# A change to a kernel

A Trainium2 kernel in Tile. Each change is traced through the code before it is run; then its result is given, and at the end why.

## The inputs

From the reference program:

~~~python
D_MODEL = 1024
BATCH = 1
SEQ = 256
DEPTH = 2
HEAD_DIM = 64
ATTN_HEADS = 8
ATTN_WIDTH = ATTN_HEADS * HEAD_DIM
GLA_HEADS = 4
GLA_DK = 64
GLA_DV = 128
GLA_K_WIDTH = GLA_HEADS * GLA_DK
GLA_V_WIDTH = GLA_HEADS * GLA_DV
GLA_GATE_RANK = 16
GLA_TAU = 16.0
GLA_CHUNK = 64
MIX_WIDTH = ATTN_WIDTH + GLA_V_WIDTH
IN_WIDTH = 3 * ATTN_WIDTH + 2 * GLA_K_WIDTH + 2 * GLA_V_WIDTH + GLA_GATE_RANK
D_FF = -(-8 * D_MODEL // (3 * 256)) * 256
ROPE_THETA = 500000.0
ROPE_DIM = HEAD_DIM // 4
DILATED_PATTERNS = ((128, 1), (512, 4), (2048, 16))
N_PATTERNS = len(DILATED_PATTERNS)
N_KEYS = DILATED_PATTERNS[0][0] // DILATED_PATTERNS[0][1] + 1
Q_BLOCK = 128
RMS_EPS = 1e-6
F32 = jnp.float32
DEPTH_2 = 1
N_HEADS_FOX = 8
N_HEADS_MOBA = 8
FOX_WIDTH = N_HEADS_FOX * HEAD_DIM
MOBA_WIDTH = N_HEADS_MOBA * HEAD_DIM
MIX_WIDTH_2 = FOX_WIDTH + MOBA_WIDTH
IN_WIDTH_2 = 3 * FOX_WIDTH + 3 * MOBA_WIDTH + N_HEADS_FOX
MOBA_BLOCK = 256
MOBA_TOPK = 3
MOBA_Q_CHUNK = 64
TOP_K = 4
def setup_inputs(seed=0):
    out = dict(first_inputs(seed))
    for name, value in second_inputs(seed + 1).items():
        if name != "x":
            out[name + "_2"] = value
    return out
def setup_inputs(seed=0):
    import zlib
    import numpy as np
    out = dict(_drawn_inputs(seed))
    spreads = {}
    factors = {'b_ada_2': 4.525,
     'g_pre_mix_2': 6.004,
     'g_post_mix_2': 5.861,
     'b_forget_2': 8.0,
     'rel_bias_2': 3.91,
     'g_pre_ffn_2': 2.726,
     'g_post_ffn_2': 8.0,
     'b_router_2': 6.478,
     'b_gate_up_2': 8.0,
     'b_down_2': 52.876}
    for name, (base, spread) in spreads.items():
        noise = np.random.default_rng([zlib.crc32(name.encode()), seed]).standard_normal(out[name].shape)
        drawn = base * np.exp(spread * noise) if base else spread * noise
        out[name] = jnp.asarray(drawn.astype(out[name].dtype))
    for name, factor in factors.items():
        out[name] = (out[name] * factor).astype(out[name].dtype)
    return out
~~~

## The kernel

This version passes the check below. Parts that the changes do not touch are left out, as marked.

~~~python
import math
from contextlib import ExitStack, contextmanager
import numpy as np
import concourse.bass as bass
import concourse.tile as tile
from concourse import mybir
F32 = mybir.dt.float32
BF16 = mybir.dt.bfloat16
F32R = mybir.dt.float32r
I32 = mybir.dt.int32
U32 = mybir.dt.uint32
AF = mybir.ActivationFunctionType
ALU = mybir.AluOpType
AX = mybir.AxisListType
PSUM = bass.MemoryType.PSUM
DRAM = bass.MemoryType.DRAM
P = 128
T = 256
D = 1024
KC = D // P
DFF = 2816
NF = DFF // P
NE = 32
NEG = -1e30
# ... lines 25 to 30 stand in the diff
NREG = 4
C_ROPE = 0
C_DIL = C_ROPE + 32
C_CAU = C_DIL + T
NCST = C_CAU + T
C_IOTA = P
def constants():
    c = np.zeros((P, NCST), np.float32)
    p = np.arange(P)
    half = 8
    inv = (np.float32(500000.0) ** (-(np.arange(half, dtype=np.float32) * np.float32(2.0)) / np.float32(16))).astype(np.float32)
    for t in range(2):
        ang = (p + P * t).astype(np.float32)[:, None] * inv[None, :]
        c[:, C_ROPE + 16 * t: C_ROPE + 16 * t + 8] = np.cos(ang)
        c[:, C_ROPE + 16 * t + 8: C_ROPE + 16 * t + 16] = np.sin(ang)
    dist = P + p[:, None] - np.arange(T)[None, :]
    mult = ((dist >= 0) & (dist <= 128)).astype(np.int64)
    mult += (dist >= 0) & (dist % 4 == 0)
    mult += (dist >= 0) & (dist % 16 == 0)
    c[:, C_DIL:C_DIL + T] = np.where(mult > 0, np.log(np.maximum(mult, 1)), NEG)
    c[:, C_CAU:C_CAU + T] = np.where(dist >= 0, 0.0, NEG)
    u = p[:, None]
    t = p[None, :]
    msk = np.zeros((P, P + 7 * 64), np.float32)
    msk[p, p] = 1
    lev = np.zeros((P, 9 * P), np.float32)
    lev[:, :P] = u > t
    lev[:, 8 * P:] = u <= t
    for i, n in enumerate(LEVELS):
        base = t // n * n
        mid = base + n // 2
        right = (t >= mid) & (u >= mid) & (u <= t)
        left = (t < mid) & (u > t) & (u < mid)
        lev[:, (1 + i) * P:(2 + i) * P] = right | left
        same = (u // n) == (t // n)
        right = (t % n >= n // 2)[0]
        msk[:, P + i * 64:P + (i + 1) * 64] = (same & (u % n < n // 2))[:, right]
    idio = np.zeros((P, 2 * P), np.float32)
    idio[p, p] = 1.0
    idio[:, C_IOTA:] = np.arange(1, P + 1)[None, :]
    d = np.arange(T)
    f = np.maximum(d, 1).astype(np.float32)
    large = 16 + (np.log(f / np.float32(16)) / np.float32(math.log(128 / 16)) * np.float32(16)).astype(np.int32)
    bucket = np.where(d < 16, d, np.minimum(large, 31))
    oh = np.zeros((P, 384), np.float32)
# ... lines 76 to 81 left out
def kernel_body(ctx, tc, I, out, stop=None, dbg=None):
    nc = tc.nc
    V, S, G, TE = nc.vector, nc.scalar, nc.gpsimd, nc.tensor
    cpool = ctx.enter_context(tc.tile_pool(name="cpool", bufs=1))
    xpool = ctx.enter_context(tc.tile_pool(name="xpool", bufs=1))
# ... lines 87 to 89 left out
    psum = dense.enter_context(tc.tile_pool(name="psum", bufs=8, space=PSUM, reuse_waits="tile"))
    dram = ctx.enter_context(tc.tile_pool(name="dram", bufs=1, space=DRAM))
    uid = [0]
    order = {}
    def nm(s):
        uid[0] += 1
        return f"{s}_{uid[0]}"
    def ps():
        return psum.tile([P, 512], F32, tag="ps", name=nm("ps"))
# ... lines 99 to 106 left out
    ident = idio[:, :P]
    mhalf = cpool.tile([P, 4], F32, name="mhalf")
    G.memset(mhalf, -0.5)
# ... lines 110 to 116 left out
    lastd = dram.tile([1, D], F32, name="lastd")
    homed = dram.tile([2, P, D], F32, name="homed")
    cumd = dram.tile([8, T], F32, name="cumd")
    def rstd_from(ss, width):
# ... lines 121 to 123 left out
        G.tensor_tensor(out=r[:, :n], in0=r[:, :n], in1=mhalf[:, :n], op=ALU.pow)
        return r
    def square_sum(src, dst, scale=1.0):
        S.activation(jpool.tile([P, 512], BF16, tag="junk", name=nm("junk"))[:, :src.shape[1]], src, AF.Square, scale=scale, accum_out=dst)
    def rstd_row(halves, junk=None):
        ss, r = small(2, "ss"), small(4, "rstd")
        for i, a in enumerate(halves):
            if junk is None:
                square_sum(a, ss[:, i:i + 1], 1.0 / 32.0)
            else:
                S.activation(junk(), a, AF.Square, scale=1.0 / 32.0, accum_out=ss[:, i:i + 1])
        G.tensor_scalar(out=r[:, :1], in0=ss[:, 0:1], scalar1=ss[:, 1:2], scalar2=EPS, op0=ALU.add, op1=ALU.add)
        G.tensor_tensor(out=r[:, :1], in0=r[:, :1], in1=mhalf[:, :1], op=ALU.pow)
        return r
    def gain(row, queue=nc.scalar):
        g = npool.tile([P, D], F32, tag="gain", name=nm("gain"), bufs=3)
        queue.dma_start(g, row.partition_broadcast(P))
        return g
    def halves(a):
        return [a[:, i * 512:(i + 1) * 512] for i in range(2)]
    def normed(t, gn, dst=None, shift=None):
        xn = dst if dst is not None else npool.tile([P, D], F32, tag="xn", name=nm("xn"), bufs=3)
        if shift is not None:
            for a, b, g in zip(halves(xn), halves(h[:, t, :]), halves(gn)):
                V.tensor_tensor(out=a, in0=b, in1=g, op=ALU.mult)
        if gn is first_gain:
# ... lines 150 to 152 left out
        else:
            r = rstd_row(halves(h[:, t, :]))
        for i, a in enumerate(halves(xn)):
            if shift is not None:
                V.scalar_tensor_tensor(a, a, r[:, 0:1], halves(shift)[i], ALU.mult, ALU.add)
            else:
                order[V] = V.scalar_tensor_tensor(a, halves(h[:, t, :])[i], r[:, 0:1], halves(gn)[i], ALU.mult, ALU.mult)
        return xn
    class Split:
# ... lines 162 to 167 left out
        def fill(self, src, groups, tok):
            for i, g in enumerate(groups):
                q = ps()
                for j in range(4):
                    TE.transpose(q[:, j * P:(j + 1) * P], src[:, (4 * i + j) * P:(4 * i + j + 1) * P], ident)
                qv = q.rearrange("p (a b) -> p a b", a=4)
                hv = self.hi[g][:, :, tok]
                order[S] = S.copy(hv, qv)
                order[V] = V.tensor_tensor(out=self.lo[g][:, :, tok], in0=qv, in1=hv.bitcast(F32), op=ALU.subtract)
    def two(a):
        return [a[:, 0:4, :], a[:, 4:8, :]]
    def toks(t):
        return slice(t * P, (t + 1) * P)
    def post_norm(t, banks, gp):
        r = rstd_row(banks)
        mg = npool.tile([P, D], F32, tag="xn", name=nm("mg"), bufs=3)
        for a, b, g in zip(halves(mg), banks, halves(gp)):
            V.tensor_tensor(out=a, in0=b, in1=g, op=ALU.mult)
        for a, b in zip(halves(h[:, t, :]), halves(mg)):
            V.scalar_tensor_tensor(a, b, r[:, 0:1], a, ALU.mult, ALU.add)
    class Piece:
        def __init__(self, raw, store=None):
            self.raw, self.store, self.w = raw, store, None
        def split(self):
            if self.w is None:
                if self.store is not None:
# ... lines 194 to 205 left out
    def mm3(o, ah, al, bh, bl, first, last):
        TE.matmul(o, lhsT=ah, rhs=bh, start=first, stop=False)
        TE.matmul(o, lhsT=al, rhs=bh, start=False, stop=False)
        order[TE] = TE.matmul(o, lhsT=ah, rhs=bl, start=False, stop=last)
# ... lines 210 to 225 left out
    def mm_tok(o, x, piece, k0, nk, ks, t):
        wh, wl = piece.split()
        for k in range(2):
            kc = k0 + k
            sl = slice(k * 512, (k + 1) * 512)
            mm3(o, x.h(kc, toks(t)), x.l(kc, toks(t)), wh[:, sl], wl[:, sl], kc == ks[0], kc == ks[1])
# ... lines 232 to 236 left out
    def side(todo, n=1):
        for _ in range(n):
            if todo:
                todo.pop(0)()
    def gemm_tok(w, c0, x, todo):
        o = [ps(), ps()]
        for i, p in enumerate(load_tok(w, c0, 0) + load_tok(w, c0, 4)):
# ... lines 244 to 247 left out
    class First:
# ... lines 249 to 254 left out
        def ready(self):
            if self.pieces is None:
# ... lines 257 to 261 left out
        def queued(self):
            with ExitStack() as st:
                for ins in self.after:
                    st.enter_context(tc.issue_after(ins))
                yield
        def run(self, x, stores, late, done):
            for p, st in zip(self.pieces[1], stores):
# ... lines 269 to 274 left out
            for t in range(2):
                o = [ps(), ps()]
                for b, pieces in zip(o, self.pieces):
                    for i, p in enumerate(pieces):
                        mm_tok(b, x, p, 2 * i, KC, (0, KC - 1), t)
                    if then is not None:
# ... lines 281 to 286 left out
    def gemm_feat(w, c0, x, evac, todo):
        for i in range(2):
            for j, p in enumerate(load_feat(w, c0 + 256 * i)):
# ... lines 290 to 293 left out
    class Out:
# ... lines 295 to 297 left out
        def load(self, g):
            return [(half, 4 * g + 2 * i, p) for half in range(2) for i, p in enumerate(load_tok(self.w, half * 512, 4 * g))]
        def front(self, x, todo):
            self.banks = [[ps(), ps()] for _ in range(2)]
# ... lines 302 to 306 left out
        def rear(self, x, t, ready=None):
            for i, (half, k0, p) in enumerate(self.back):
                mm_tok(self.banks[t][half], x, p, k0, KC, (0, KC - 1), t)
                if i == 1 and ready is not None:
                    ready()
    def attention(qT, k, v1, bias, dst):
        sa, sb, sc = [], [], []
        for u in range(4):
# ... lines 315 to 317 left out
            def scores(t=t, h0=h0, nk=nk, st=st):
                s = st["s"] = mix.tile([P, 4, T], F32, tag="s", name=nm("s"), bufs=2)
                qs = [ps()[:, :2 * nk].rearrange("p (a k) -> p a k", a=2) for _ in range(2)]
                for i in range(2):
                    for a, q in enumerate(qs):
                        rows, blk = slice(64 * a, 64 * a + 64), h0 // 2 + i
                        TE.matmul(q[:, i, :], lhsT=qT[rows, blk, toks(t)], rhs=k[rows, blk, :nk], start=True, stop=True)
                for a, q in enumerate(qs):
# ... lines 326 to 332 left out
            def transposes(t=t, st=st):
                s = st["s"]
                pT = st["pT"] = mix.tile([P, 2, 4, P], F32, tag="pT", name=nm("pT"), bufs=2)
                for kt in range(t + 1):
                    q = ps()
                    for j in range(4):
                        TE.transpose(q[:, j * P:(j + 1) * P], s[:, j, kt * P:(kt + 1) * P], ident)
                    (V.tensor_copy if kt else S.copy)(pT[:, kt].rearrange("p a b -> p (a b)"), q)
            def values(t=t, h0=h0, st=st):
                o = ps()
                ov = o[:, :4 * 65].rearrange("p (a d) -> p a d", a=4)
                for j in range(4):
                    for kt in range(t + 1):
                        TE.matmul(ov[:, j, :], lhsT=st["pT"][:, kt, j, :], rhs=v1[:, kt, h0 + j, :], start=kt == 0, stop=kt == t)
                rec = small(4, "rec")
                V.reciprocal(rec, ov[:, :, 64])
                V.tensor_tensor(out=dst[:, t, h0 * 64:(h0 + 4) * 64].rearrange("p (a d) -> p a d", a=4), in0=ov[:, :, :64],
                                in1=rec.unsqueeze(2).to_broadcast([P, 4, 64]), op=ALU.mult)
# ... lines 351 to 354 left out
    def qk_transpose(src, t, dst, scale=None):
        q = ps()
        for b in range(4):
            TE.transpose(q[:, b * P:(b + 1) * P], src[:, b * P:(b + 1) * P], ident)
        qv = q.rearrange("p (b k) -> p b k", b=4)
        if scale is None:
            S.copy(dst[:, :, toks(t)], qv)
        else:
            S.activation(dst[:, :, toks(t)], qv, AF.Copy, scale=scale)
    def rope(src, t):
# ... lines 365 to 369 left out
        V.tensor_tensor(out=a, in0=v, in1=cs[:, 0:8].unsqueeze(1).unsqueeze(1).to_broadcast(ab), op=ALU.mult)
        V.tensor_tensor(out=b, in0=v, in1=cs[:, 8:16].unsqueeze(1).unsqueeze(1).to_broadcast(ab), op=ALU.mult)
        V.tensor_tensor(out=v[:, :, 0, :], in0=a[:, :, 0, :], in1=b[:, :, 1, :], op=ALU.subtract)
        V.tensor_tensor(out=v[:, :, 1, :], in0=a[:, :, 1, :], in1=b[:, :, 0, :], op=ALU.add)
    def log_sigmoid(dst, z, shape, post):
        e = mix.tile(shape, F32, tag="pT", name=nm("lse"), bufs=2)
        V.scalar_tensor_tensor(e, z, -1.0, z, ALU.mult, ALU.min)
        S.activation(e, e, AF.Exp)
        S.activation(e, e, AF.Ln, bias=1.0)
# ... lines 379 to 381 left out
    def ada_step():
# ... lines 383 to 399 left out
        if half:
            q = ps()
            for j in range(4):
                TE.matmul(q[:, 4 * j:4 * j + 4], lhsT=m[:, j * P:(j + 1) * P], rhs=mhalf, start=True, stop=True)
            V.tensor_scalar_mul(col[:, 4 * i:4 * i + 4], q[:, 0:16].rearrange("p (a b) -> p a b", b=4)[:, :, 0], -2.0)
            if i == 5:
                q = ps()
                TE.transpose(q[0:24, :P], col, ident)
                V.tensor_tensor(out=row, in0=row, in1=q[0:24, :P], op=ALU.add)
                nc.scalar.dma_start(modd.rearrange("a (b f) -> (a b) f", f=P)[4 * g - 20:4 * g + 4], row)
    def mod_row(part, tag="xn", bufs=3):
        g = npool.tile([P, D], F32, tag=tag, name=nm("mod"), bufs=bufs)
        nc.scalar.dma_start(g, modd[part].partition_broadcast(P))
        return g
    def mixer1(lay, x, start, late, done, ready, gains):
        w = I["w_in"][lay]
        todo = []
        def tile_(shape, tag, bufs=1, dtype=F32):
            return mix.tile(shape, dtype, tag=tag, name=nm(tag), bufs=bufs)
        def f32r(tag, bufs=1, n=1024):
# ... lines 420 to 433 left out
        todo.append(start.run(x, [lambda: (f32r("big", 4), f32r("big", 4))] * 2 + [lambda: (f32r("pT", 2), f32r("pT", 2)), lambda: (f32r("A"), f32r("sr"))], late, first))
# ... lines 435 to 440 left out
        def bias(t, heads):
            b = cst[:, C_DIL + (P if t == 0 else 0):C_DIL + T]
            return b.unsqueeze(1).to_broadcast([P, 2, (t + 1) * P])
# ... lines 444 to 459 left out
        def gates():
            z = tile_([P, 512], "pT", 2)
            q = ps()
            for t in range(2):
                TE.matmul(q[:, t * T:(t + 1) * T], lhsT=lowT[:, toks(t)], rhs=wg, start=True, stop=True)
# ... lines 465 to 473 left out
        def evac_gqk(b, o):
            if b < 2:
                for a in range(2):
                    rows = slice(64 * a, 64 * a + 64)
                    S.activation(qbd[rows, b, :, a, :], o[rows].rearrange("p (t k) -> p t k", t=2), AF.Copy, scale=0.125)
# ... lines 479 to 481 left out
        E = [[tile_([P, 8 * P], "big", 4) for _ in range(2)] for _ in range(2)]
        def decays(pr, t):
            for half in range(2):
                q = ps()
                c0 = t * P + half * 512
                TE.matmul(q, lhsT=gh[:, t, toks(pr)], rhs=wlev[:, c0:c0 + 512], start=True, stop=False)
                TE.matmul(q, lhsT=gl[:, t, toks(pr)], rhs=wlev[:, c0:c0 + 512], start=False, stop=True)
# ... lines 489 to 497 left out
        def level(pr, t, i):
            Av = A[:, t, 2 * pr:2 * pr + 2, :]
            qs, ks = qbd[:, pr, t], kT[:, pr, toks(t)]
            if i < 0:
                q = ps()[:, :T]
                TE.matmul(q, lhsT=ks, rhs=qs, start=True, stop=True)
                V.copy_predicated(Av, msk[:, :P].unsqueeze(1).to_broadcast([P, 2, P]), q.rearrange("p (a k) -> p a k", a=2))
# ... lines 505 to 512 left out
            G.tensor_tensor(out=qt, in0=right(qs), in1=right(e.unsqueeze(1)).to_broadcast(half), op=ALU.mult)
# ... lines 514 to 517 left out
            V.copy_predicated(right(Av), ms.unsqueeze(1).to_broadcast(half), q.rearrange("p (a b n) -> p a b n", a=2, n=n // 2))
        def cross(pr, t):
            if t == 0:
                kx[pr] = tile_([P, P], "kx", 2)
                V.tensor_tensor(out=kx[pr], in0=kT[:, pr, toks(0)], in1=E[pr][0][:, 0:P], op=ALU.mult)
            else:
                qx = tile_([P, 2, P], "qx", 1)
                e = E[pr][1][:, 7 * P:8 * P]
                G.tensor_tensor(out=qx, in0=qbd[:, pr, 1], in1=e.unsqueeze(1).to_broadcast([P, 2, P]), op=ALU.mult)
# ... lines 527 to 540 left out
        def att_fill(t):
# ... lines 542 to 545 left out
            m.fill(att[:, t, :], (0,), toks(t))
# ... lines 547 to 559 left out
        def gla_out(t):
            q = ps()
            ov = q.rearrange("p (a d) -> p a d", a=4)
            for hd in range(4):
                if t == 1:
                    TE.matmul(ov[:, hd, :], lhsT=X[:, hd, :], rhs=gv[:, 0, toks(hd)], start=True, stop=False)
                TE.matmul(ov[:, hd, :], lhsT=A[:, t, hd, :], rhs=gv[:, t, toks(hd)], start=t == 0, stop=True)
# ... lines 567 to 570 left out
            for hd in range(4):
                V.scalar_tensor_tensor(go[t][:, toks(hd)], ov[:, hd, :], r[:, hd:hd + 1], sr[:, t, toks(hd)], ALU.mult, ALU.mult)
        def gla_fill(t):
            if t == 0:
                for part in (m.hi, m.lo):
                    part.append(tile_([P, 4, T], "pT", 2, F32R))
            m.fill(go[t], (1,), toks(t))
# ... lines 578 to 588 left out
    def ffn1(lay, x, start, late, done, ready):
        ah = ffn.tile([P, NF, T], F32R, tag="ah", name=nm("ah"))
        al = ffn.tile([P, NF, T], F32R, tag="al", name=nm("al"))
        def store():
            return [ffn.tile([P, 1024], F32R, tag="store", name=nm("store"), bufs=8) for _ in range(2)]
        def sg_tile():
            return ffn.tile([P, 512], F32, tag="sg", name=nm("sg"), bufs=2)
        def first(t, g, u):
# ... lines 597 to 599 left out
            return lambda: Split([ah[:, 0:4, :]], [al[:, 0:4, :]]).fill(a, (0,), toks(t))
        then = start.run(x, [store] * 4, late, first)
        for b in range(2, NF // 2):
            ws = [load_feat(I[name][lay], b * 256) for name in ("w_gate", "w_up")]
            for j in range(2):
                q = ps()
                for which in range(2):
                    mm_feat(q[:, which * T:(which + 1) * T], x, ws[which][j])
# ... lines 608 to 617 left out
        def mm_down(f, p, t, last=None):
            if last is None:
                last = f == NF - 1
            wh, wl = p.split()
            for half in range(2):
                sl = slice(half * 512, (half + 1) * 512)
                mm3(res[t][half], ah[:, f, toks(t)], al[:, f, toks(t)], wh[:, sl], wl[:, sl], f == 0, last)
# ... lines 625 to 639 left out
        order = list(range(NF - 4, NF)) + list(range(NF - 8, NF - 4))
        for f in order:
            mm_down(f, pieces[f], 1, f == order[-1])
            if f == order[5]:
# ... lines 644 to 647 left out
    with ExitStack() as cx:
# ... lines 649 to 665 left out
        def early():
# ... lines 667 to 678 left out
            nc.gpsimd.dma_start(toep.rearrange("p a m -> a p m"), rv.unsqueeze(1).to_broadcast([8, P, 384]))
            S.activation(cond, cond, AF.Silu)
        def finish(gpost, gpre, shift, nxt):
            def done(t, banks):
                post_norm(t, banks, gpost())
                xn = normed(t, gpre(), shift=shift() if shift else None)
                return lambda: nxt.fill(xn, (0, 1), toks(t))
# ... lines 686 to 688 left out
        with tc.issue_after(order[V].ins):
            starts[0].pieces[0][0].split()
        x.fill(xn0, (0, 1), toks(0))
        starts[0].after = [order[S].ins, order[V].ins]
# ... lines 693 to 696 left out
        late = lambda: x.fill(xn1, (0, 1), toks(1))
        for lay in range(2):
# ... lines 699 to 707 left out
            with tc.tile_pool(name="mix", bufs=1, side="right", reuse_waits="tile") as mix:
# ... lines 709 to 724 left out
            with tc.tile_pool(name="ffn", bufs=1, side="right", reuse_waits="tile") as ffn:
# ... lines 726 to 729 left out
        def mixer2(x, start, late, done):
# ... lines 731 to 738 left out
            k_a, k_b = [tile_([P, 4, T], "k", 2) for _ in range(2)]
            v1_a, v1_b = [tile_([P, 2, 8, 65], "v1", 2) for _ in range(2)]
            keep = [f32r("s", 2), f32r("s", 2), f32r("pT", 2), f32r("pT", 2)]
            mb = tile_([P, 8, T], "mb")
            fT, one, cum = [tile_([8, T], tag) for tag in ("fT", "one", "cum")]
            qT_a, qT_b = [tile_([P, 4, T], "qT", 2) for _ in range(2)]
# ... lines 745 to 761 left out
            def forget():
# ... lines 763 to 766 left out
                nc.scalar.dma_start(fb1, cumd.partition_broadcast(P))
                G.tensor_tensor(out=fb0, in0=fb1[:, :, :P], in1=cst[:, C_CAU + P:C_CAU + T].unsqueeze(1).to_broadcast([P, 8, P]), op=ALU.add)
                G.tensor_tensor(out=fb1, in0=fb1, in1=cst[:, C_CAU:C_CAU + T].unsqueeze(1).to_broadcast([P, 8, T]), op=ALU.add)
# ... lines 770 to 775 left out
            def evac_q(qT):
                return lambda b, o: S.activation(qT[:, b, :], o, AF.Copy, scale=0.125)
# ... lines 778 to 790 left out
            for t in range(2):
                m.fill(att[0][:, t, :], (0,), toks(t))
# ... lines 793 to 795 left out
            todo += [lambda: (bc[0](), bb[2](), ba[3]()), lambda: (bc[2](), bb[1]()), lambda: (bc[1](), bb[3]()), lambda: (bc[3](), m.fill(att[1][:, 0, :], (1,), toks(0)))]
# ... lines 797 to 799 left out
            def rear():
# ... lines 801 to 803 left out
                m.fill(att[1][:, 1, :], (1,), toks(1))
# ... lines 805 to 815 left out
                with tc.issue_after(order["mg"].ins):
                    slots(0)
                    spread(0, (0,))
                with tc.issue_after(order[V].ins):
# ... lines 820 to 823 left out
                with tc.issue_after(order[TE].ins):
# ... lines 825 to 829 left out
                with tc.issue_after(order[V].ins):
# ... lines 831 to 835 left out
        def late_mix(late=late):
# ... lines 837 to 847 left out
            nc.scalar.dma_start(lastd.rearrange("o (p c) -> (o p) c", c=8), gf[:, 0:8])
            rc = g["router"]
            nc.scalar.dma_start(rc[:, :KC * NE].rearrange("p (k e) -> p k e", k=KC), I["w_router"].rearrange("(k p) e -> p k e", p=P))
            nc.scalar.dma_start(rc[:, KC * NE:KC * NE + NE], I["b_router"][0].partition_broadcast(P))
# ... lines 852 to 854 left out
        def shifted_bias():
            rc, q = g["router"], ps()
            for kc in range(KC):
                TE.matmul(q[:, :NE], lhsT=g["gf"][:, 16 + kc:17 + kc].to_broadcast([P, P]), rhs=rc[:, kc * NE:(kc + 1) * NE], start=kc == 0, stop=kc == KC - 1)
            b = rc[:, KC * NE:KC * NE + NE]
            V.tensor_tensor(out=b, in0=b, in1=q[:, :NE], op=ALU.add)
        def done(t, banks):
# ... lines 862 to 865 left out
            ht, xt = halves(h[:, t, :]), halves(xm[:, t, :])
            for a, b, c in zip(halves(mg), banks, halves(g["post"])):
                order["mg"] = V.tensor_tensor(out=a, in0=b, in1=c, op=ALU.mult)
            def rest():
                for i, a in enumerate(halves(mg)):
                    V.scalar_tensor_tensor(ht[i], a, r[:, 0:1], ht[i], ALU.mult, ALU.add)
                    V.tensor_tensor(out=xt[i], in0=ht[i], in1=halves(g["pre"])[i], op=ALU.mult)
                g.setdefault("r", []).append(rstd_row(ht))
            return rest
        def columns(t):
            for c in range(0, KC, 4):
                q = ps()
                for j in range(4):
                    TE.transpose(q[:, j * P:(j + 1) * P], xm[:, t, (c + j) * P:(c + j + 1) * P], ident)
                S.copy(xf[:, c:c + 4, toks(t)], q.rearrange("p (a b) -> p a b", a=4))
        def rows(t):
            for a, b in zip(halves(xm[:, t, :]), halves(g["shift"])):
                V.scalar_tensor_tensor(a, a, g["r"][t][:, 0:1], b, ALU.mult, ALU.add)
        iot = idio[:, C_IOTA:C_IOTA + NE]
        def logits(t):
            if t == 0:
                rw = g["rw"] = npool.tile([P, 512], F32, tag="xn", name="rw", bufs=3)
                G.memset(rw[:, :P], 1.0)
                g["xt"] = [ps() for _ in range(2)]
                g["lg"] = []
            q = ps()
            for kc in range(KC):
                order[TE] = TE.matmul(q[:, :NE], lhsT=xf[:, kc, t * P:(t + 1) * P], rhs=g["router"][:, kc * NE:(kc + 1) * NE], start=kc == 0, stop=kc == KC - 1)
# ... lines 894 to 918 left out
        def onehot(dst, slot0, pm, g=None):
            order[V] = V.tensor_scalar(out=dst, in0=idio[:, C_IOTA + slot0:C_IOTA + slot0 + dst.shape[1]], scalar1=pm, scalar2=g, op0=ALU.is_equal,
                            op1=ALU.bypass if g is None else ALU.mult)
        def spread(e, ts=(0, 1)):
            for j in range(2):
                for t in ts:
# ... lines 925 to 927 left out
        def first_up(ts=(0, 1), kcs=range(KC)):
            for kc in kcs:
                for t in ts:
# ... lines 931 to 948 left out
        with tc.tile_pool(name="mix", bufs=1, side="right", reuse_waits="tile") as mix:
# ... lines 950 to 960 left out
        class Expert:
            def __init__(self, up, down, split=False, queue=nc.sync):
                self.up, self.down, self.ws, self.wd, self.split, self.queue = up, down, [], [], split, queue
            def load(self, n):
                for _ in range(n):
                    r = etile()
                    if len(self.ws) < KC:
                        order["load"] = self.queue.dma_start(r, self.up(len(self.ws)))
                        self.ws.append(r)
                    else:
                        k = len(self.wd)
# ... lines 972 to 976 left out
                        self.wd.append(r)
            def rest(self):
                self.load(KC + KC // 2 - len(self.ws) - len(self.wd))
        def expert(e):
            return Expert(lambda kc: I["w_gate_up"][e, kc * P:(kc + 1) * P, :], lambda b: I["w_down_2"][e, b * 256:(b + 1) * 256, :], e == NE - 1)
        first = expert(0)
        first.load(EARLY)
        rear()
        if stop == "mix2":
            return dump(h)
    with ExitStack() as cx:
        mo = cx.enter_context(tc.tile_pool(name="mo", bufs=2, reuse_waits="tile"))
        for t in range(2):
            nc.scalar.dma_start(homed[t], h[:, t, :])
        bb = mo.tile([P, 2, 512], F32R, name="bb", bufs=1)
        now = mo.tile([P, 9, NE], F32, name="now", bufs=1)
        qe = mo.tile([P, 2, NE], F32, name="qe", bufs=1)
        xmh = mo.tile([P, 2, D], F32R, name="xmh", bufs=1)
        xml = xpool.tile([P, 2, D], F32R, tag="xl", name="xml")
        mo2 = cx.enter_context(tc.tile_pool(name="mo2", bufs=2, reuse_waits="tile"))
        V.tensor_tensor(out=qe.rearrange("p a e -> p (a e)"), in0=ident[:, :64], in1=ident[:, 64:], op=ALU.add)
        ring3 = cx.enter_context(tc.tile_pool(name="ring3", bufs=1, reuse_waits="tile"))
        def g1(banks, xt, ws, kcs):
            for kc in kcs:
                for b in range(2):
                    for a in range(2):
                        c0 = b * D + a * 512
                        order[TE] = TE.matmul(banks[b][64 * a:64 * a + 64, :], lhsT=xt[:, kc, :], rhs=ws[kc][:, c0:c0 + 512], start=kc == 0, stop=kc == KC - 1)
        ARMS = [mybir.EngineType.PE, mybir.EngineType.Activation, mybir.EngineType.DVE]
        def load_bias():
            ball = mo.tile([P, 2, 512], F32, tag="yh", name="ball", bufs=1)
            with tc.issue_after(held):
                for i in range(2):
                    nc.sync.dma_start(ball[64 * i:64 * i + 64], I["b_gate_up"].rearrange("(b r) f -> r b f", b=2))
            S.copy(bb, ball)
            V.tensor_sub(bb[64:], ball[64:], bb[64:].bitcast(F32))
        def bias(banks, e):
            pick = mo.tile([P, 2, 64], F32R, tag="pick", name=nm("pick"), bufs=1)
            order[G] = G.tensor_copy(pick, qe[:, :, e:e + 1].to_broadcast([P, 2, 64]))
            for b in range(2):
                TE.matmul(banks[b], lhsT=pick.rearrange("p a n -> p (a n)"), rhs=bb[:, b, :], start=False, stop=False)
        def act(a, banks, gs=None):
            gl, ln = banks
            V.tensor_scalar(out=a, in0=gl, scalar1=7.0, scalar2=None, op0=ALU.min)
            order[S] = S.activation(gl, a, AF.Sigmoid, scale=1.702)
            V.tensor_scalar(out=ln, in0=ln, scalar1=7.0, scalar2=-7.0, op0=ALU.min, op1=ALU.max)
            if gs is None:
                V.tensor_tensor(out=a, in0=a, in1=gl, op=ALU.mult)
# ... lines 1025 to 1037 stand in the diff
                for b, q in enumerate(qs):
                    c0 = (f % 2) * D + b * 512
                    TE.matmul(q[at[b], :], lhsT=aT[:, f % 4, 64 * (f // 4):64 * (f // 4) + 64], rhs=wd[f // 2][:, c0:c0 + 512], start=f == 0, stop=f == KC - 1)
            for b, q in enumerate(qs):
                S.copy(y[0][at[b], b, :], q[at[b], :])
                V.tensor_tensor(out=y[1][at[b], b, :], in0=q[at[b], :], in1=y[0][at[b], b, :].bitcast(F32), op=ALU.subtract)
        def places():
            pT = mo2.tile([P, 2, T], F32R, tag="pT", name=nm("pT"), bufs=2)
            q = ps()
            for t in range(2):
                TE.transpose(q[:, t * P:(t + 1) * P], posf[:, t, :P], ident)
            S.copy(pT[:, 0, :], q[:, :T])
            S.copy(pT[0:64, 1, :], q[64:128, :T])
            V.tensor_copy(pT[64:128, 1, :], q[0:64, :T])
            return pT
        def slot_gates(e):
            q = ps()
            for t in range(2):
                TE.matmul(q[:, 0:2], lhsT=posf[:, t, :P], rhs=gate[:, t, e:e + 2], start=t == 0, stop=t == 1)
            gs = mo2.tile([P, 2], F32, tag="gs", name=nm("gs"), bufs=2)
            for j in range(2):
                for i, copy in enumerate((S.copy, V.tensor_copy)):
                    copy(gs[64 * i:64 * i + 64, j:j + 1], q[64 * j:64 * j + 64, j:j + 1])
            return gs
        def turned(pT, pg):
            n = pg.shape[2]
            q = ps()
            for t in range(2):
                TE.transpose(q[0:n, t * P:(t + 1) * P], pg[:, t, :], ident)
            S.copy(pT[0:n, :], q[0:n, :T])
        def sums(q, pT, y, t, b, first):
            for i in range(2):
                TE.matmul(q, lhsT=pT[:, b, toks(t)], rhs=y[i][:, b, :], start=first and i == 0, stop=i == 1)
        def combine(pT, y):
            for t in range(2):
                for b, a in enumerate(halves(acc[:, t, :])):
# ... lines 1074 to 1082 stand in the diff
        def extra_xt(slot0, pm):
            op = mo.tile([P, 2, 32], F32R, tag="opos", name=nm("opos"), bufs=1)
            for t in range(2):
                onehot(op[:, t, :], slot0, pm(t))
            xt = mo2.tile([P, KC, 32], F32, tag="aT", name=nm("oxt"), bufs=1)
            q = ps()
            for kc in range(KC):
                for t in range(2):
                    for i, part in enumerate((xmh, xml)):
                        TE.matmul(q[:, 32 * kc:32 * kc + 32], lhsT=part[:, t, kc * P:(kc + 1) * P], rhs=op[:, t, :], start=t + i == 0, stop=t + i == 2)
            S.copy(xt.rearrange("p k n -> p (k n)"), q[:, :KC * 32])
            return xt
        def extra_in(a, xt, sel, ws):
            banks = [ps()[:, :256] for _ in range(2)]
            for b in range(2):
                for i in range(4):
                    TE.matmul(banks[b][32 * i:32 * i + 32, :], lhsT=sel(i // 2).to_broadcast([P, 32]),
                              rhs=bb[:, b, 256 * (i % 2):256 * (i % 2) + 256].bitcast(F32), start=True, stop=False)
            for kc in range(KC):
                for b in range(2):
                    for i in range(4):
                        c0 = b * D + 256 * i
                        TE.matmul(banks[b][32 * i:32 * i + 32, :], lhsT=xt[:, kc, :], rhs=ws[kc][:, c0:c0 + 256], start=False, stop=kc == KC - 1)
            act(a, banks)
        def combine4(pT, y):
            for t in range(2):
                for i in range(4):
                    q, r, a = ps()[:, :256], slice(32 * i, 32 * i + 32), acc[:, t, 256 * i:256 * i + 256]
                    TE.matmul(q, lhsT=pT[r, toks(t)], rhs=y[r, :], start=True, stop=True)
                    V.tensor_tensor(out=a, in0=a, in1=q, op=ALU.add)
        def copies4(v):
            return v.unsqueeze(1).to_broadcast([P, 4, 32])
        def extra_out(a, slot0, pm, gt, wd, pg=None):
            if pg is None:
                pg = mo2.tile([P, 512], F32, tag="g", name=nm("opg"), bufs=1)[:, :256]
            pg = pg.rearrange("p (a b) -> p a b", a=2)
            for t in range(2):
                V.tensor_scalar(out=pg[:, t, :].rearrange("p (a b) -> p a b", a=4), in0=copies4(idio[:, C_IOTA + slot0:C_IOTA + slot0 + 32]),
                                scalar1=pm(t), scalar2=gt(t), op0=ALU.is_equal, op1=ALU.mult)
            q = ps()
            for j in range(2):
                TE.transpose(q[:, j * P:(j + 1) * P], a.rearrange("p (n k) -> p k n", k=2)[:, j, :], ident)
            aT = mo2.tile([P, 4, P], F32, tag="aT", name=nm("oaT"), bufs=1)
            aT, oy = aT[:, :2, :], aT[:, 2:, :].rearrange("p a b -> p (a b)")
            S.copy(aT.rearrange("p a b -> p (a b)"), q[:, :256])
# ... lines 1128 to 1130 left out
            for f in range(KC):
                for i in range(4):
                    c0 = (f % 2) * D + 256 * i
                    TE.matmul(q[32 * i:32 * i + 32, :], lhsT=aT[:, f % 2, 32 * (f // 2):32 * (f // 2) + 32], rhs=wd[f // 2][:, c0:c0 + 256], start=f == 0, stop=f == KC - 1)
            S.copy(oy, q)
            combine4(oT, oy)
        def pick_up(banks=None):
            n, c = (2, 192) if banks is None else (4, P)
            if banks is None:
                banks = [ps() for _ in range(4)]
                for kc in range(KC):
                    for t in range(2):
                        for i, part in enumerate((xmh, xml)):
# ... lines 1144 to 1146 left out
            for i, q in enumerate(banks):
                (V.tensor_copy if i % 2 else S.copy)(x[:, n * i:n * i + n, :c], q[:, :n * c].rearrange("p (a b) -> p a b", a=n))
            return x
        def begin(e, w):
            banks = [psum.tile([P, 512], F32, tag="g1", name=nm("g1")) for _ in range(2)]
            xe = xt[:, :, 64 * (e % 2):64 * (e % 2) + 64]
            g1(banks, xe, w.ws, range(AHEAD))
            if e:
                bias(banks, e)
            return w, banks, xe, xt[:, :, P + 32 * (e % 2):P + 32 * (e % 2) + 32]
        def many(spare):
            most = nc.values_load(cmax[0:1, 0:1], min_val=0, max_val=2 * T)
            with tc.If(most > 96):
# ... lines 1160 to 1169 left out
                a1, pg = spare[:, :256], spare[:, 256:]
                with tc.For_i(0, NE, 1) as ei:
                    one = spool.tile([1, 1], I32, tag="ne", name="one", bufs=2)
                    V.tensor_copy(one, now[0:1, 6, 0:1])
                    with tc.If(nc.values_load(one[0:1, 0:1], min_val=0, max_val=2 * T) > 96):
                        w = Expert(lambda kc: I["w_gate_up"][bass.ds(ei, 1), kc * P:(kc + 1) * P, :].rearrange("o p f -> (o p) f"),
                                   lambda b: I["w_down_2"][bass.ds(ei, 1), b * 256:(b + 1) * 256, :].rearrange("o p f -> (o p) f"))
                        w.rest()
                        for c in range(6):
                            pm = lambda t: now[:, 7 * (c // 4) + t, 0:1]
                            extra_in(a1, extra_xt(32 * (c % 4), pm), lambda q: now[:, 4 + q, 0:1], w.ws)
                            extra_out(a1, 32 * (c % 4), pm, lambda t: now[:, 2 + t, 0:1], w.wd, pg)
                    for i in range(0, 9, 3):
                        then = mo2.tile([P, T], F32, tag="oT", name="then", bufs=1)[:, :3 * NE].rearrange("p (a e) -> p a e", a=3)
                        V.tensor_copy(then[:, :, :NE - 1], now[:, i:i + 3, 1:])
                        V.tensor_copy(now[:, i:i + 3, :NE - 1], then[:, :, :NE - 1])
                carry(fin)
                end()
        def counts(e):
            return nc.values_load_multi_w_load_instructions(cnt[0:1, e:e + NREG], engines=ARMS, min_val=0, max_val=T,
                                                            skip_runtime_bounds_check_because="they are compared with constants and nothing else")[1]
        xt = pick_up(g["xt"])
        dense.close()
        psum = ctx.enter_context(tc.tile_pool(name="psum2", bufs=4, space=PSUM))
        first.rest()
        nxt = begin(0, first)
        with tc.issue_after(order[TE].ins):
            ahead = places(), slot_gates(0)
            ns = counts(0)
        y = last = None
        for e in range(NE):
            j = e % 2
            w, banks, xe, xs = nxt
            if e % NREG == 0 and e:
                ns = later
            n = ns[e % NREG]
            if j == 0:
                pT, gs = ahead
            if j and e + 1 < NE:
                spread(e + 1)
            if e == 0:
                nw = expert(1)
                nw.load(len(RING2) - KC - KC // 2)
                held = order["load"].ins
# ... lines 1214 to 1220 stand in the diff
                nw.rest()
            a = mo2.tile([P, 512], F32, tag="g", name=nm("g"), bufs=1)
            act(a, banks, gs[:, j:j + 1])
            if e == 0:
                with tc.issue_after(order[S].ins), tc.issue_after(order[V].ins):
                    for t in range(2):
                        S.copy(xmh[:, t, :], xm[:, t, :])
                        V.tensor_sub(xml[:, t, :], xm[:, t, :], xmh[:, t, :].bitcast(F32))
                acc = xpool.tile([P, 2, D], F32, tag="xh", name="acc")
                G.memset(acc, 0.0)
            more = mo2.tile([P, 256], F32, tag="og", name=nm("og"), bufs=1)
            pm, gt = (lambda t: posm[:, t, e:e + 1]), (lambda t: gate[:, t, e:e + 1])
            sel = lambda q: qe[:, q, e:e + 1]
            if e:
                with tc.If(n > 64):
                    extra_in(more, xs if e > 1 else extra_xt(64, pm), sel, w.ws)
            if e + 1 == NE:
                gp2 = mo.tile([P, KC * 192], F32, tag="xt", name="gp2", bufs=1)
                gp2, spare = gp2[:, :D], gp2[:, D:D + 512]
                nc.scalar.dma_start(gp2, lastd[0].partition_broadcast(P))
                home = etile().rearrange("p (t d) -> p t d", t=2)
                for t in range(2):
                    nc.sync.dma_start(home[:, t, :], homed[t])
                cmax = spool.tile([1, 1], I32, tag="ne", name="cmax", bufs=2)
                V.scalar_tensor_tensor(cmax, cnt[0:1, 0:1], 32.0, cnt[0:1, NE:NE + 1], ALU.add, ALU.max)
            with tc.issue_after(through):
                if e % NREG == NREG // 2 and e + NREG // 2 < NE:
                    later = counts(e + NREG // 2)
                if j and e + 1 < NE:
                    xt = pick_up()
                    ahead = places(), slot_gates(e + 1)
                if j == 0:
                    if last is not None:
                        combine(*last)
                    if e == NE // 2:
                        g4, bd = [mo.tile([P, 2, 512], F32, tag=tag, name=nm(tag), bufs=1) for tag in ("yh", "yl")]
                        g4, bd = g4[:, :, :P], bd[:, 0, :256]
                        gT = mo2.tile([P, T], F32, tag="oT", name="gT", bufs=1)
                        nc.scalar.dma_start(bd, I["b_down"])
                        for t in range(2):
                            G.tensor_copy(g4[:, t, :].rearrange("p (a b) -> p a b", a=4), copies4(gate[:, t, :]))
                        turned(gT, g4)
# ... lines 1263 to 1271 stand in the diff
                    if e + 1 == NE:
                        carry(fin, True)
            if e + 1 < NE:
                nxt = begin(e + 1, nw)
            if j:
                last = pT, y
        place = turn[0]
        def end():
# ... lines 1280 to 1288 stand in the diff
            for t in range(2):
                for a, b, o in zip(halves(res[:, t, :]), halves(home[:, t, :]), halves(out[t * P:(t + 1) * P, :])):
                    V.scalar_tensor_tensor(a, a, r[t][:, 0:1], b, ALU.mult, ALU.add)
                    nc.sync.dma_start(o, a)
        end()
        many(spare)
def quarters(b):
    return b.reshape(b.shape[0], 4, -1).transpose(1, 0, 2).reshape(4 * b.shape[0], -1)
def layout(inputs):
    a = {k: np.ascontiguousarray(v) for k, v in inputs.items()}
    return {
        "x": a["x"][0], **constants(), "c": a["c_2"][0].reshape(KC, P).T,
        "gmix": np.concatenate([a["attn_out_norm"], a["gla_out_norm"]], 1), "mix_pre_norm": a["mix_pre_norm"], "ffn_pre_norm": a["ffn_pre_norm"],
        "g_pre_mix": a["g_pre_mix_2"], "g_pre_ffn": a["g_pre_ffn_2"],
        "mix_post_norm": a["mix_post_norm"], "ffn_post_norm": a["ffn_post_norm"], "w_in": a["w_in"],
        "gla_w_gate_up": a["gla_w_gate_up"], "gla_b_gate": a["gla_b_gate"], "w_out": a["w_out"], "w_gate": a["w_gate"],
        "w_up": a["w_up"], "w_down": a["w_down"], "w_ada": a["w_ada_2"][0], "b_ada": a["b_ada_2"], "g_post_mix": a["g_post_mix_2"],
        "w_in_2": a["w_in_2"][0], "b_forget": a["b_forget_2"], "rel_bias": a["rel_bias_2"], "w_out_2": a["w_out_2"][0],
        "g_post_ffn": a["g_post_ffn_2"], "w_router": a["w_router_2"][0], "b_router": a["b_router_2"],
        "w_gate_up": a["w_gate_up_2"][0], "b_gate_up": quarters(a["b_gate_up_2"][0]), "w_down_2": a["w_down_2"][0], "b_down": quarters(a["b_down_2"][0]),
    }
_OUTS = [((T, D), "float32")]
def kernel(**inputs):
    import concourse.bacc as _bacc
    from concourse.bass_utils import run_bass_kernel_spmd as _run
    nc = _bacc.Bacc("TRN2", target_bir_lowering=False, num_devices=1)
    arrays, aps = {}, {}
    for name, a in layout(inputs).items():
        a = np.ascontiguousarray(a)
        arrays[f"in_{name}_dram"] = a
        aps[name] = nc.dram_tensor(f"in_{name}_dram", a.shape, mybir.dt.from_np(a.dtype), kind="ExternalInput").ap()
    out = nc.dram_tensor("out_0_dram", (T, D), F32, kind="ExternalOutput").ap()
    with tile.TileContext(nc) as tc:
        with ExitStack() as ctx:
            kernel_body(ctx, tc, aps, out)
    r = _run(nc, [arrays], core_ids=[0])
    return r.results[0]["out_0_dram"].reshape(1, T, D)
~~~

## The check

Each version is built for the chip and then run in the instruction-level simulator with its race detector on. The run must end, and the outputs must be finite and agree with the reference within bounds. A version can fail by a data race, a semaphore race, a deadlock, NaN or inf, wrong values, a read of memory that it has not written, or a refusal by the build. The simulator fills memory that was never written with NaN and refuses most reads of bytes that still belong to an earlier tile. Tile gives a tile its slot at its first write; tiles of one tag take their slots in the order in which the code first writes them, while other ready work may be reordered; a deadlock over slots is found when the kernel is built.

## Change 1, to the kernel above

~~~diff
--- before.py
+++ after.py
@@ -25,6 +25,7 @@
 EPS = 1e-6
 LEVELS = (128, 64, 32, 16, 8, 4, 2)
 AHEAD = 2
+MIDWAY = 5
 HOME = 99
 RING2 = (-1, 0, 1, -1, 2, 3, 4, 5, 6, 7, -1, -1, 8, 9, 10, 11, 12, HOME)
 EARLY = 10
@@ -1025,13 +1026,16 @@
             else:
                 V.scalar_tensor_tensor(a, a, gs, gl, ALU.mult, ALU.mult)
             order[V] = V.scalar_tensor_tensor(a, ln, 1.0, a, ALU.add, ALU.mult)
-        def g2(a, wd, y, j):
+        def g2(a, wd, y, j, between=None):
             q = ps()
             av = a.rearrange("p (b n k) -> p b k n", b=2, k=2)
             for i in range(4):
-                TE.transpose(q[:, i * P:(i + 1) * P], av[:, i // 2, i % 2, :], ident)
+                turned_a = TE.transpose(q[:, i * P:(i + 1) * P], av[:, i // 2, i % 2, :], ident)
             aT = mo2.tile([P, 4, P], F32, tag="aT", name=nm("aT"), bufs=1)
             S.copy(aT.rearrange("p a b -> p (a b)"), q)
+            if between is not None:
+                with tc.issue_after(turned_a.ins):
+                    between()
             qs = [ps(), ps()]
             at = [slice(64 * (b ^ j), 64 * (b ^ j) + 64) for b in range(2)]
             for f in range(KC):
@@ -1074,9 +1078,10 @@
                     q = ps()
                     sums(q, pT, y, t, b, True)
                     V.tensor_tensor(out=a, in0=a, in1=q, op=ALU.add)
-        def carry(banks, again=False):
-            for t in range(2):
-                for a, q in zip(halves(acc[:, t, :]), banks[t]):
+        def carry(banks, again=False, ts=(0, 1), bs=(0, 1)):
+            for t in ts:
+                for b in bs:
+                    a, q = acc[:, t, b * 512:(b + 1) * 512], banks[t][b]
                     if again:
                         TE.matmul(q, lhsT=ident, rhs=a, start=False, stop=True)
                     TE.matmul(q, lhsT=ident, rhs=a, start=True, stop=False)
@@ -1214,7 +1219,14 @@
                 load_bias()
                 g1(banks, xe, w.ws, range(AHEAD, KC - 1))
                 bias(banks, 0)
-            g1(banks, xe, w.ws, range(KC - 1 if e == 0 else AHEAD, KC))
+            if e + 1 == NE:
+                g1(banks, xe, w.ws, range(AHEAD, MIDWAY))
+                fin = [[psum.tile([P, 512], F32, tag="g1", name=nm("fin")) for _ in range(2)] for _ in range(2)]
+                with tc.issue_after(order[TE].ins):
+                    carry(fin, ts=(0,))
+                    g1(banks, xe, w.ws, range(MIDWAY, KC))
+            else:
+                g1(banks, xe, w.ws, range(KC - 1 if e == 0 else AHEAD, KC))
             through = order[TE].ins
             if e + 1 < NE:
                 nw = expert(e + 1) if e else nw
@@ -1263,9 +1275,8 @@
                         combine4(gT, bd)
                     y = [mo.tile([P, 2, 512], F32R, tag=tag, name=nm(tag), bufs=1) for tag in ("yh", "yl")]
                 if e + 1 == NE:
-                    fin = [[psum.tile([P, 512], F32, tag="g1", name=nm("fin")) for _ in range(2)] for _ in range(2)]
-                    carry(fin)
-            g2(a, w.wd, y, j)
+                    carry(fin, ts=(1,), bs=(0,))
+            g2(a, w.wd, y, j, (lambda: carry(fin, ts=(1,), bs=(1,))) if e + 1 == NE else None)
             if e:
                 with tc.If(n > 64):
                     extra_out(more, 64, pm, gt, w.wd)
@@ -1280,9 +1291,12 @@
             r = []
             turn[0] = place
             res = etile().rearrange("p (t d) -> p t d", t=2)
+            pT, y = last
+            for b in range(2):
+                for i in range(2):
+                    for t in range(2):
+                        TE.matmul(fin[t][b], lhsT=pT[:, b, toks(t)], rhs=y[i][:, b, :], start=False, stop=i == 1)
             for t in range(2):
-                for b, q in enumerate(fin[t]):
-                    sums(q, *last, t, b, False)
                 r.append(rstd_row(fin[t], lambda: mo2.tile([P, 512], F32, tag="g", name=nm("junk"), bufs=1)))
                 for a, q, g in zip(halves(res[:, t, :]), fin[t], halves(gp2)):
                     V.tensor_tensor(out=a, in0=q, in1=g, op=ALU.mult)
~~~

### Trace

1. The hunks in order.
 - `MIDWAY = 5`: a new constant used to split a kc range.
 - `g2`: new argument `between`; the transpose result is kept as `turned_a`; `between()` runs after the copy into `aT`, under `tc.issue_after(turned_a.ins)`.
 - `carry`: gains `ts` and `bs`; slices `acc` as `acc[:, t, b * 512:(b + 1) * 512]` in place of `halves`.
 - Loop head at e = 31: `g1` is split at 5, the four `fin` tiles (psum tag "g1") are created here, and `carry(fin, ts=(0,))` writes two of them.
 - Old carry place: now only `fin[1][0]`. `fin[1][1]` is carried inside `g2`.
 - `end()`: the sums become an inline b, i, t loop over `fin`, with `pT, y = last` local.

2. kc coverage at e = 31. `begin(31, nw)` ran `range(AHEAD)`, so kc 0 and 1, with start at kc 0. The new code runs `range(2, 5)`, then `range(5, 8)`; stop is at kc 7. Each kc appears once, and e = 1..30 take the else branch with `range(2, 8)`. At e = 0 the else branch gives `range(7, 8)` after the earlier `range(2, 7)`. `through = order[TE].ins` follows both branches and names the kc 7 matmul, since `g1` sets `order[TE]` on each trip. Coverage is complete.

3. Slots of tag "g1". The pool is `bufs=4`, each tile one 2 KiB bank. First writes in code order: `begin(30)` two tiles, `begin(31)` two, then `fin[0][0]`, `fin[0][1]`, `fin[1][0]`, `fin[1][1]`. When `fin[0]` is first written, the expert 31 pair holds two slots. Is there room for two more? The expert 30 pair was last read in `act` of trip 30, by the op that multiplies by `gl` and the op that reads `ln`; both stand before that trip's `begin(31)`. So `fin[0]` takes those two banks, and Tile makes PE wait for the readers.

4. Could `fin[1]` deadlock? It needs the expert 31 banks. Their last readers are in `act(a, banks, gs[:, j:j + 1])` of trip 31, which needs kc 5..7 of `g1`. Those matmuls write banks already held and need no new slot. The chain is g1 5..7, then act, then `fin[1][0]`, and nothing in it depends on `fin[1]`. Creating all four tiles early takes no slot, since a slot is given at the first write. For `fin[1][1]`, the transposes named by `turned_a` read `a`, whose last writer is the op reading `ln`; both banks are therefore read out before the carry is issued. No cycle appears.

5. The issue edges. The block at the loop head waits on the kc 4 matmul, which precedes everything traced inside. `g2` stands outside `with tc.issue_after(through)`, and its edge goes to the last of four transposes, traced before. All edges point backwards in the code. `TE.transpose` must return an object with `.ins`; the printed lines use that field on matmul results, and Vector and Scalar results too. Its use on a transpose is new and cannot be confirmed from a printed line, yet a transpose is described as a matmul in transpose mode.

6. Is `acc` final when `fin[0]` reads it earlier? Writers of `acc` in the expert loop: the memset at e = 0; `combine(*last)` only for j = 0, last at e = 30; `combine4(gT, bd)` at e = 16; `extra_out` through `combine4(oT, oy)` at the end of each trip's If. Between the start of trip 31 and the old carry place the printed calls are `g1`, the early `carry`, `act`, `extra_in`, the loads of `gp2` and `home`, and `cmax`. None writes `acc`: `extra_in` writes banks of tag "ps" and `more`. So the early read sees trip 30's result, with the dependency on its adds kept by Tile. The value equals the one read before the change.

7. If trip 31 does run `extra_out`, `acc` changes after the carries. Then `carry(fin, True)` uses the default `ts` and `bs`, covers all four banks, closes each group and restarts it with start=True, which overwrites. All four were first written before that If, the last inside `g2`. The late carry is thus complete on both paths.

8. The written bits. Every `fin` tile fills its own bank, [P, 512] fp32. The Trainium skill's page on PSUM says that a first matmul clears the bits of the whole bank over its quadrants and that two groups open at once in one bank and quadrant, if both start that way, would upset each other. Here the interleaved `g1` group, the "ps" groups of `extra_in` and `g2`, and `fin` lie in different banks, so an open `fin[0]` group survives them.

9. The `carry` slices: b = 0 gives 0:512, b = 1 gives 512:1024, the same halves. `banks[t][b]` matches the old zip. `many` calls `carry(fin)` with the defaults and gets all four.

10. The loop in `end()`. For `fin[0][0]`: i = 0 adds `yh` with stop False, i = 1 adds `yl` with stop True, both start=False onto the carried acc. The three other banks are alike. The old `sums(..., False)` gave start False twice and stop at i = 1: the same four pairs of products, now reordered over banks only. `y` and `pT` are assigned in `end()`, hence local, and are set before use; `last` is only read there. `last = pT, y` is set at the bottom of trip 31, before `end()` is called.

11. Does a reader meet an unfinished bank? `rstd_row(fin[t], ...)` follows all eight matmuls in code; Tile orders Scalar after PE per bank. On the second call, from `many`, `carry(fin)` restarts the groups first. The "g" junk tiles come in the same order as before.

12. "ps" slots in `g2`: `q`, then two of `qs`, four available; `carry` takes none. Operands of the moved matmuls are `ident` and `acc`, both fp32 in SBUF, with output in PSUM, so they are legal. Scoping: the lambda reads `fin` when `g2` calls it, at e = 31, where it is set.

13. Weighing. The riskiest new access is the early `fin[0]` carry, for both its banks and its `acc` value. It is closed by the `act` of trip 30 for the banks, and by `if j == 0` before `combine(*last)` for the value. No fault was found; the left-out lines and the transpose's return object are the remaining doubt. The forecast is a pass.

Verdict before the run: it passes the check (chance of passing: 90 in 100).

### Result

The version passed the check. It also gave the right result on a Trainium2 chip.

## Why change 1 passed

A near version deadlocked:

~~~text
DeadlockException: Deadlock detected!
Tile ps_2919_17460 (needed by I-17403, BassTileLoopBlock from kernel.py::1172) is waiting for a slot of tag 'ps' of pool 'psum2' (bufs=4); only 2 of that tag's slots are held (by fin_2869_17114, fin_2870_17115), but this control-flow block can't start until as many are free as its body uses.
If the tiles on a line above must be live at the same time, raise bufs= for their tag or give some of them another tag.
  line 1336, in kernel: with tile.TileContext(nc) as tc:
~~~

From that version to this one (the hunks that bear on the fault; 3 others are left out):

~~~diff
--- before.py
+++ after.py
@@ -1218,5 +1222,5 @@
             if e + 1 == NE:
                 g1(banks, xe, w.ws, range(AHEAD, MIDWAY))
-                fin = [[psum.tile([P, 512], F32, tag=tag, name=nm("fin")) for _ in range(2)] for tag in ("g1", "ps")]
+                fin = [[psum.tile([P, 512], F32, tag="g1", name=nm("fin")) for _ in range(2)] for _ in range(2)]
                 with tc.issue_after(order[TE].ins):
                     carry(fin, ts=(0,))
@@ -1277,6 +1276,6 @@
                     y = [mo.tile([P, 2, 512], F32R, tag=tag, name=nm(tag), bufs=1) for tag in ("yh", "yl")]
                 if e + 1 == NE:
-                    carry(fin, ts=(1,))
-            g2(a, w.wd, y, j)
+                    carry(fin, ts=(1,), bs=(0,))
+            g2(a, w.wd, y, j, (lambda: carry(fin, ts=(1,), bs=(1,))) if e + 1 == NE else None)
             if e:
                 with tc.If(n > 64):
~~~

The change could most easily have broken on slots: four `fin` tiles live from trip 31 until the last `end()`, two of them now written before trip 31's `act`. The line that keeps it right is `fin = [[psum.tile([P, 512], F32, tag="g1", name=nm("fin")) for _ in range(2)] for _ in range(2)]`. All four sit on tag "g1", whose four slots fall free in time: two were last read in trip 30's `act`, two in trip 31's `act`. The second pair is first written only by `carry(fin, ts=(1,), bs=(0,))` and, inside `g2`, by the `bs=(1,)` carry.

In the near version the second pair took tag "ps". The message names its holders, `fin_2869_17114` and `fin_2870_17115`, two of four slots of 'ps' in 'psum2', and a `BassTileLoopBlock` that could not start. That block is the `For_i` in `many`: the loop stands at line 1171 of the kernel before the change, and the hunk headers make the near version one line longer up to trip 31's hunk, which gives the message's line 1172. There `fin` stays live across it because `carry(fin)` and `end()` follow it, while its body takes more "ps" tiles than two; `extra_out` alone brings `q` and the eight of `combine4` (two `t` by four `i`). The message gives the reason for this block: it "can't start until as many are free as its body uses", and the two left free were too few. With "g1" holding all of `fin`, the four "ps" slots are free there. The build stopped, so nothing of the near version reached a chip.

The trace in hindsight. The forecast was right. Steps 3 and 4 decided it: four "g1" slots, the freeing reads in `act`, and no chain back to `fin`. Steps 6, 7 and 11 closed the values and the restart from `many`. Step 12 counted "ps" slots only in `g2` ("`carry` takes none"), which holds, but the control-flow blocks that need "ps" slots were not weighed; that is the place where the near version broke. The doubt of step 5 over the transpose's `.ins` is settled by the pass. Step 6 leaned on the printed calls, and the loop's body is printed in full, with the lines before `nw.rest()` in the diff.

To carry over. To carry over: when accumulators in PSUM stay live across a control-flow block whose body does not use them, count the free slots of each tag that the block's body uses, since the block can't start while too few of them are free; keep such long-lived tiles on a tag the body does not use.
